# A change to a kernel

A Trainium2 kernel in Tile for eight cores. Each change is traced through the code before it is run; then its result is given, and at the end why.

## The inputs

From the reference program:

~~~python
D_MODEL = 1024
BATCH = 1
SEQ = 256
DEPTH = 1
MEM_LEN = 256
MOBA_HEADS = 8
MOBA_HEAD_DIM = 64
MOBA_BLOCK = 256
MOBA_TOPK = 3
MOBA_Q_CHUNK = 32
RET_HEADS = 4
RET_QK_DIM = 128
RET_V_DIM = 128
RET_CHUNK = 128
ROPE_BASE = 10000.0
MEM_HEADS = 4
MEM_HEAD_DIM = 128
REL_BUCKETS = 32
REL_MAX_DIST = 2048
D_FF = 2816
CONV_WIDTH = 3
EPS = 1e-6
NEG_INF = -1e30
MOBA_W = MOBA_HEADS * MOBA_HEAD_DIM
RET_QK_W = RET_HEADS * RET_QK_DIM
RET_V_W = RET_HEADS * RET_V_DIM
MEM_W = MEM_HEADS * MEM_HEAD_DIM
IN_SIZES = (MOBA_W, MOBA_W, MOBA_W, RET_QK_W, RET_QK_W, RET_V_W, RET_V_W, MEM_W, D_MODEL, D_MODEL, D_MODEL)
IN_SPLIT_AT = tuple(int(s) for s in np.cumsum(IN_SIZES)[:-1])
D_IN = int(sum(IN_SIZES))
kernel_name = "hybrid_moba_retention_memory_block"
_drawn_inputs = setup_float32
def setup_float32(seed: int = 0) -> dict:
    key = jax.random.key(0)
    ks = jax.random.split(key, 18)
    f32 = jnp.float32
    L = DEPTH
    def dense(k, shape, fan_in):
        return jax.random.normal(k, shape, f32) * fan_in ** -0.5
    def gain(k, shape):
        return 1.0 + 0.02 * jax.random.normal(k, shape, f32)
    return {
        "x": jax.random.normal(ks[0], (BATCH, SEQ, D_MODEL), f32),
        "mem": jax.random.normal(ks[1], (BATCH, MEM_LEN, D_MODEL), f32),
        "g_mix": gain(ks[2], (L, D_MODEL)),
        "w_in": dense(ks[3], (L, D_MODEL, D_IN), D_MODEL),
        "rel_bias": 0.5 * jax.random.normal(ks[4], (REL_BUCKETS, MOBA_HEADS), f32),
        "ret_gn_gain": gain(ks[5], (L, RET_V_W)),
        "g_mem": gain(ks[6], (L, D_MODEL)),
        "w_mem_kv": dense(ks[7], (L, D_MODEL, 2 * MEM_W), D_MODEL),
        "w_br_attn": dense(ks[8], (L, MOBA_W, D_MODEL), MOBA_W),
        "w_br_ret": dense(ks[9], (L, RET_V_W, D_MODEL), RET_V_W),
        "w_br_mem": dense(ks[10], (L, MEM_W, D_MODEL), MEM_W),
        "w_out": dense(ks[11], (L, D_MODEL, D_MODEL), D_MODEL),
        "g_ffn": gain(ks[12], (L, D_MODEL)),
        "w_up": dense(ks[13], (L, D_MODEL, 2 * D_FF), D_MODEL),
        "conv_w": dense(ks[14], (L, CONV_WIDTH, 2 * D_FF), CONV_WIDTH),
        "conv_b": 0.02 * jax.random.normal(ks[15], (L, 2 * D_FF), f32),
        "w_down": dense(ks[16], (L, D_FF, D_MODEL), D_FF),
        "g_final": gain(ks[17], (D_MODEL,)),
    }
def setup_float32(seed=0):
    import zlib
    import numpy as np
    out = dict(_drawn_inputs(seed))
    spreads = {}
    factors = {'g_mix': 3.677,
     'ret_gn_gain': 7.899,
     'g_mem': 8.0,
     'g_ffn': 13.132,
     'conv_b': 12.597,
     'g_final': 8.229,
     'rel_bias': 2.822}
    for name, (base, spread) in spreads.items():
        noise = np.random.default_rng([zlib.crc32(name.encode()), seed]).standard_normal(out[name].shape)
        drawn = base * np.exp(spread * noise) if base else spread * noise
        out[name] = jnp.asarray(drawn.astype(out[name].dtype))
    for name, factor in factors.items():
        out[name] = (out[name] * factor).astype(out[name].dtype)
    return out
def setup_inputs():
    return {k: jnp.asarray(v).astype(jnp.bfloat16) for k, v in setup_float32(0).items()}
~~~

## The kernel

This version passes the check below. Lines that stand in the diff are not repeated here, as marked.

~~~python
import math
import numpy as np
import ml_dtypes
import concourse.bass as bass
from concourse import mybir
BF = mybir.dt.bfloat16
F32 = mybir.dt.float32
AF = mybir.ActivationFunctionType
OP = mybir.AluOpType
AX = mybir.AxisListType
EPS = 1e-6
GROUP = [list(range(8))]
def input_shard_spec():
    r8 = ("core_a", "core_b", "hbm")
    return {
        "rel_bias": (None, r8),
        "w_br_attn": (None, None, r8),
        "w_br_ret": (None, None, r8),
        "w_br_mem": (None, None, r8),
        "w_out": (None, None, r8),
        "g_ffn": (None, r8),
        "w_down": (None, None, r8),
        "g_final": (r8,),
    }
def _bf(a):
    return np.ascontiguousarray(np.asarray(a, np.float32).astype(ml_dtypes.bfloat16))
def _constants():
    ident = np.eye(128, dtype=np.float32)
    half = 64
    inv = 10000.0 ** (-np.arange(half, dtype=np.float32) / half)
    ang = np.arange(256, dtype=np.float32)[:, None] * inv[None, :]
    cos, sin = np.cos(ang).T, np.sin(ang).T
    cos = np.concatenate([cos, cos], 0)
    sin = np.concatenate([sin, -sin], 0)
    rot = np.concatenate([cos, sin], 1)
    lg = np.log1p(-np.power(2.0, -5.0 - np.arange(4, dtype=np.float32)))
    j = np.arange(128)[:, None]
    i = np.arange(256)[None, :]
    dec = np.zeros((4, 128, 384), np.float32)
    for h in range(4):
        d0 = np.where(i >= j, np.exp(lg[h] * np.maximum(i - j, 0)), 0.0)
        d1 = np.where(i[:, :128] >= j, np.exp(lg[h] * np.maximum(i[:, :128] - j, 0)), 0.0)
        dec[h] = np.concatenate([d0, d1], 1) * (128 ** -0.5)
    onehot = np.zeros((33, 512), np.float32)
    for jj in range(511):
        d = jj - 255
        if d < 0:
            onehot[32, jj] = -1e30
            continue
        if d < 16:
            b = d
        else:
            b = 16 + int(np.float32(np.log(np.float32(d) / np.float32(16))) / np.float32(math.log(128.0)) * np.float32(16))
            b = min(b, 31)
        onehot[b, jj] = 1.0
    onehot[32, 511] = -1e30
    ident = np.concatenate([ident, ident[::-1]], 1)
    return _bf(ident), _bf(rot), _bf(dec), _bf(onehot)
def kernel(tc, ins, outs):
    nc = tc.nc
    out = outs[0]
    ident_np, rot_np, dec_np, onehot_np = _constants()
    ident_d = nc.inline_tensor(ident_np, "c_ident")
    rot_d = nc.inline_tensor(rot_np, "c_rot")
    dec_d = nc.inline_tensor(dec_np, "c_dec")
    onehot_d = nc.inline_tensor(onehot_np, "c_onehot")
    SYNC = mybir.DependencyInfo(mybir.DependencyClass.Sync, mybir.DependencyReason.DATA)
    def after(one, first):
        tc.add_manual_dep(one.ins, first.ins.name, SYNC)
    pid = nc.partition_id()
    is_ret = pid < 4
    role = pid // 4
    head = pid % 4
    w_in = ins["w_in"][0]
# ... lines 75 to 81 stand in the diff
        psm = st.enter_context(tc.psum_pool(name="psm", bufs=6))
        def T(shape, dt, name, pool=cp):
            return pool.tile(shape, dt, name=name)
        def PT(name):
            return pst.tile([128, 1024], BF, name=name, tag="tp")
        def PM(name):
            return psm.tile([128, 512], F32, name=name, tag="mm")
        relx = T([33, 1], BF, "relx")
        nc.vector.memset(relx[:], 1.0)
        warm = T([128, 128], BF, "warm")
        nc.vector.memset(warm[:], 0.0)
# ... lines 93 to 108 stand in the diff
            kw = {} if cond is None else dict(cond=cond)
            return nc.sync.dma_start(out=dst, in_=src, **kw)
        def pk(w):
            return w.rearrange("(p k) c -> p k c", k=8)
        wa = T([128, 8, 3, 64], BF, "wa")
        for s in range(3):
            wload(wa[:, :, s, :], pk(w_in[:, bass.ds(pid * 64 + 512 * s, 64)]))
        HALF = [slice(0, 128), slice(128, 256)]
        ya_all = T([128, 4, 256], BF, "ya_all")
        yr_all = T([128, 8, 256], BF, "yr_all")
        mg_all = [T([128, 8, 128], BF, f"mg_all{m}") for m in range(2)]
        h_all = [T([128, 8, 128], BF, f"h_all{m}") for m in range(2)]
        ss_all = [T([8, 128], F32, f"ss_all{m}") for m in range(2)]
        a_all = [[T([128, n, 128], BF, f"a_all{m}{i}") for i, n in enumerate((8, 8, 6))] for m in range(2)]
        f_all = [T([128, 8, 132], BF, f"f_all{m}") for m in range(2)]
        cc = st.enter_context(
            tc.collective(
                replica_groups=GROUP,
                shared_outs=[t[:] for t in (ya_all, yr_all, *mg_all, *h_all, *ss_all, *a_all[0], *a_all[1], *f_all)],
                sems=16,
            )
        )
        sems = list(cc.sems)
        def send(dst, src, pat, **sizes):
            s = sems.pop(0)
            inc = cc.remote_dma_broadcast_einops(dst, src, remote_sem=s, repeat=pat, sizes=sizes or None)
# ... lines 135 to 144 stand in the diff
            out=toep[:],
            in_=bass.AP(tensor=b0.tensor, offset=b0.offset + 128, ap=[list(b0.ap[0]), [1, 128], [1, 256]]),
        )
        m_sb = [T([128, 1024], BF, f"m{m}") for m in range(2)]
        m0_load = wload(m_sb[0][:], ins["mem"][0, 0:128, :], role)
        after(m0_load, brow_done)
        wload(m_sb[1][:], ins["mem"][0, 128:256, :], role)
        wload(gm[:, 1, :], ins["g_mem"][0].rearrange("(p k) -> p k", k=8))
        wq = T([128, 8, 128], BF, "wq")
        wload(wq[:], pk(w_in[:, bass.ds(pid * 128 + role * 1536 + 1536, 128)]))
        wkr = T([128, 8, 128], BF, "wkr")
        wvr = T([128, 8, 128], BF, "wvr")
        wgr = T([128, 8, 128], BF, "wgr")
        wkm = T([128, 8, 128], BF, "wkm")
# ... lines 159 to 197 stand in the diff
        def row_bcast(ps, col, nm):
# ... lines 199 to 217 stand in the diff
                            ident,
# ... lines 219 to 244 stand in the diff
        nc.vector.tensor_tensor(kT[:], qk[64:128, 0:256], xbc[64:128, :], OP.mult)
        va = T([128, 2, 64], BF, "va")
        vps = PM("vps")
        for m in range(2):
# ... lines 249 to 255 stand in the diff
                nc.vector.tensor_scalar(mx[:], mx[:], scale, None, OP.mult)
# ... lines 257 to 395 stand in the diff
        def uload(s, kk):
            return wload(
                wu[:, kk * 4 : kk * 4 + 4, s, :],
# ... lines 399 to 411 stand in the diff
        for m in range(2):
            pb = PM("pb")
            for h in range(4):
                nc.tensor.matmul(pb[:, 0:128], lhsT=wba[:, h, :], rhs=ya_all[:, h, HALF[m]], start=(h == 0), stop=(h == 3))
            for b in range(2):
                for r in range(4):
                    nc.tensor.matmul(
                        pb[:, b * 128 + 128 : b * 128 + 256], lhsT=wbr[:, b * 4 + r, :], rhs=yr_all[:, b * 4 + r, HALF[m]], start=(r == 0), stop=(r == 3)
                    )
            mp = wk.tile([128, 3, 128], F32, name="mp")
# ... lines 422 to 448 stand in the diff
            recv(mg_h[m])
            hp = PM("hp")
            nc.tensor.matmul(hp[:, 0:128], lhsT=xr[:, m, :], rhs=ident2[:], start=True, stop=False)
# ... lines 452 to 475 stand in the diff
            nc.vector.tensor_copy(ssr[:], ssp[0:1, 0:128])
            hnd, _ = send(ss_all[m][:], ssr[:], "R p f -> S (R p) f")
# ... lines 478 to 484 stand in the diff
            nc.tensor.matmul(sst[:, 0:1], lhsT=ss_all[m][:], rhs=ones8[:], start=True, stop=True)
# ... lines 486 to 536 stand in the diff
            hnd, _ = send(f_all[m][:], msg[:], "R p f -> S p R f")
            f_h.append(hnd)
        for m in range(2):
            recv(f_h[m])
            ssf = T([128, 1], F32, f"ssf{m}")
            nc.vector.reduce_sum(ssf[:], f_all[m][:, :, 128:130], axis=AX.XY)
            rsqrt_cols(ssf[:], ssf[:])
            o = T([128, 8, 128], BF, f"o{m}")
            nc.vector.tensor_scalar(o[:], f_all[m][:, :, 0:128], ssf[:], None, OP.mult)
            nc.sync.dma_start(out=out[0, HALF[m], :], in_=o[:].rearrange("p r c -> p (r c)"))
~~~

## The check

Each version is built for the chip and then run in the instruction-level simulator with its race detector on. The run must end, and the outputs must be finite and agree with the reference within bounds. A version can fail by a data race, a semaphore race, a deadlock, NaN or inf, wrong values, a read of memory that it has not written, or a refusal by the build. The simulator fills memory that was never written with NaN and refuses most reads of bytes that still belong to an earlier tile. Tile gives a tile its slot at its first write; tiles of one tag take their slots in the order in which the code first writes them, while other ready work may be reordered; a deadlock over slots is found when the kernel is built.

## Change 1, to the kernel above

~~~diff
--- before.py
+++ after.py
@@ -75,7 +75,7 @@
     w_kv = ins["w_mem_kv"][0]
     from contextlib import ExitStack
     with ExitStack() as st:
-        st.enter_context(tc.manual_schedule(engines={mybir.EngineType.SP}))
+        st.enter_context(tc.manual_schedule())
         cp = st.enter_context(tc.sbuf_pool(name="cp", bufs=1))
         wk = st.enter_context(tc.sbuf_pool(name="wk", bufs=2))
         pst = st.enter_context(tc.psum_pool(name="pst", bufs=2))
@@ -93,16 +93,18 @@
         wps = PM("wps")
         for _ in range(26):
             nc.tensor.matmul(wps[:, 0:128], lhsT=warm[:], rhs=warm[:], start=True, stop=True)
-        nc.scalar.dma_start(out=relx[0:32, :], in_=ins["rel_bias"][:, :])
-        oneh = T([33, 512], BF, "oneh")
-        nc.scalar.dma_start(out=oneh[:], in_=onehot_d[:])
-        x_sb = [T([128, 1024], BF, f"x{m}") for m in range(2)]
-        for m in range(2):
-            nc.sync.dma_start(out=x_sb[m][:], in_=ins["x"][0, m * 128 : (m + 1) * 128, :])
         idj = T([128, 256], BF, "idj")
         nc.scalar.dma_start(out=idj[:], in_=ident_d[:])
         ident = idj[:, 0:128]
         flip = idj[:, 128:256]
+        nc.gpsimd.dma_start(out=relx[0:32, :], in_=ins["rel_bias"][:, :])
+        oneh = T([33, 512], BF, "oneh")
+        nc.gpsimd.dma_start(out=oneh[:], in_=onehot_d[:])
+        hot = T([128, 1], F32, "hot")
+        nc.scalar.activation(hot[:], warm[:, 0:1], AF.Exp)
+        x_sb = [T([128, 1024], BF, f"x{m}") for m in range(2)]
+        for m in range(2):
+            nc.sync.dma_start(out=x_sb[m][:], in_=ins["x"][0, m * 128 : (m + 1) * 128, :])
         gm = T([128, 2, 8], BF, "gm")
         nc.sync.dma_start(out=gm[:, 0, :], in_=ins["g_mix"][0].rearrange("(p k) -> p k", k=8))
         def wload(dst, src, cond=None):
@@ -135,10 +137,24 @@
             return (s, inc, dst), cc.last_trigger
         def recv(h):
             cc.wait_inc(h[0], h[1], acquire=[h[2]])
+        onesb = T([128, 1], BF, "onesb")
+        nc.gpsimd.memset(onesb[:], 1.0)
+        mhalf = T([128, 2], F32, "mhalf")
+        nc.gpsimd.memset(mhalf[:], -0.5)
+        ones8 = T([8, 1], F32, "ones8")
+        nc.gpsimd.memset(ones8[:], 1.0)
+        onesq = T([128, 128], F32, "onesq")
+        nc.gpsimd.memset(onesq[:], 1.0)
+        ub = [[T([128, 258], BF, f"ub{s}{i}") for i in range(3)] for s in range(2)]
+        for s in range(2):
+            for i in range(3):
+                nc.gpsimd.memset(ub[s][i][:, 0:2], 0.0)
         bps = PM("bps")
         nc.tensor.matmul(bps[0:1, :], lhsT=relx[:], rhs=oneh[:], start=True, stop=True)
         brow = T([1, 512], BF, "brow")
         brow_done = nc.vector.tensor_copy(brow[:], bps[0:1, :])
+        ident32 = T([128, 128], F32, "ident32")
+        nc.gpsimd.tensor_copy(ident32[:], ident)
         toep = T([128, 256], BF, "toep")
         b0 = brow[:]
         nc.gpsimd.dma_start(
@@ -159,39 +175,34 @@
         wvm = T([128, 8, 128], BF, "wvm")
         rot = T([128, 512], BF, "rot")
         dec = T([128, 384], BF, "dec")
+        wload(rot[:], rot_d[:], is_ret)
         wload(wkr[:], pk(w_in[:, bass.ds(head * 128 + 2048, 128)]), is_ret)
         wload(wkm[:], pk(w_kv[:, bass.ds(head * 128, 128)]), role)
-        wload(rot[:], rot_d[:], is_ret)
         wload(wvr[:], pk(w_in[:, bass.ds(head * 128 + 2560, 128)]), is_ret)
         wload(wvm[:], pk(w_kv[:, bass.ds(head * 128 + 512, 128)]), role)
-        wload(dec[:], dec_d[bass.ds(head, 1), :, :].rearrange("o p f -> (o p) f"), is_ret)
-        wload(wgr[:], pk(w_in[:, bass.ds(head * 128 + 3072, 128)]), is_ret)
+        cw = T([8, 352], BF, "cw")
+        cwv = ins["conv_w"][0].rearrange("r (s c) -> s r c", s=2)
+        for s in range(2):
+            wload(cw[s * 3 : s * 3 + 3, :], cwv[s, :, bass.ds(pid * 352, 352)])
+        wload(cw[6:8, :], ins["conv_b"].rearrange("o (s c) -> (o s) c", s=2)[:, bass.ds(pid * 352, 352)])
         gn = T([128, 1], BF, "gn")
         wload(gn[:], ins["ret_gn_gain"][0][bass.ds(head * 128, 128)].rearrange("(p o) -> p o", o=1))
         gf = T([128, 1], BF, "gf")
         wload(gf[:], ins["g_ffn"][0].rearrange("(p o) -> p o", o=1))
+        wload(dec[:], dec_d[bass.ds(head, 1), :, :].rearrange("o p f -> (o p) f"), is_ret)
+        wload(wgr[:], pk(w_in[:, bass.ds(head * 128 + 3072, 128)]), is_ret)
         wz = T([128, 8, 3, 128], BF, "wz")
-        def zload(b):
-            return wload(wz[:, :, b, :], pk(w_in[:, bass.ds(pid * 128 + 4096 + 1024 * b, 128)]))
-        zload(0)
+        for b in range(3):
+            wload(wz[:, :, b, :], pk(w_in[:, bass.ds(pid * 128 + 4096 + 1024 * b, 128)]))
+        wba = T([128, 4, 128], BF, "wba")
+        wload(wba[:], ins["w_br_attn"][0].rearrange("(p h) c -> p h c", h=4))
+        wbr = T([128, 8, 128], BF, "wbr")
+        wload(wbr[:, 0:4, :], ins["w_br_ret"][0].rearrange("(h p) c -> p h c", p=128))
+        wload(wbr[:, 4:8, :], ins["w_br_mem"][0].rearrange("(h p) c -> p h c", p=128))
+        xr = T([128, 2, 128], BF, "xr")
+        wload(xr[:], ins["x"][0][:, bass.ds(pid * 128, 128)].rearrange("(m p) c -> p m c", p=128))
         gm32 = T([128, 2, 8], F32, "gm32")
         nc.vector.tensor_copy(gm32[:, 0, :], gm[:, 0, :])
-        ident32 = T([128, 128], F32, "ident32")
-        nc.gpsimd.tensor_copy(ident32[:], ident)
-        ident2 = T([128, 128], BF, "ident2")
-        nc.gpsimd.tensor_scalar(ident2[:], ident, 2.0, None, OP.mult)
-        onesb = T([128, 1], BF, "onesb")
-        nc.gpsimd.memset(onesb[:], 1.0)
-        mhalf = T([128, 2], F32, "mhalf")
-        nc.gpsimd.memset(mhalf[:], -0.5)
-        ones8 = T([8, 1], F32, "ones8")
-        nc.gpsimd.memset(ones8[:], 1.0)
-        onesq = T([128, 128], F32, "onesq")
-        nc.gpsimd.memset(onesq[:], 1.0)
-        ub = [[T([128, 258], BF, f"ub{s}{i}") for i in range(3)] for s in range(2)]
-        for s in range(2):
-            for i in range(3):
-                nc.gpsimd.memset(ub[s][i][:, 0:2], 0.0)
         def rsqrt_cols(dst, src):
             nc.gpsimd.tensor_scalar(dst, src, EPS, None, OP.add)
             nc.gpsimd.tensor_tensor(dst, dst, mhalf[:, 0 : src.shape[1]], OP.pow)
@@ -199,19 +210,21 @@
             dg = T([128, 128], F32, nm)
             nc.vector.tensor_scalar(dg[:], ident32[:], col, None, OP.mult)
             nc.tensor.matmul(ps, lhsT=onesq[:], rhs=dg[:], start=True, stop=True)
-        def norm_transpose(src, gi, nm):
-            dstT = T([128, 8, 256], BF, nm + "T")
+        def squares(src, nm):
             ss = T([128, 2], F32, nm + "ss")
             rs = T([128, 2], F32, nm + "rs")
             for m in range(2):
                 junk = wk.tile([128, 1024], BF, name="junk")
                 nc.scalar.activation(junk[:], src[m][:], AF.Square, scale=1.0 / 32.0, accum_out=ss[:, m : m + 1])
             rsqrt_cols(rs[:], ss[:])
+            return rs
+        def raw_transpose(src, gi, nm, on_act):
+            dstT = T([128, 8, 256], BF, nm + "T")
             for q in range(4):
                 tp = PT("tp")
-                for k2 in range(2):
-                    k = q * 2 + k2
-                    for m in range(2):
+                for m in range(2):
+                    for k2 in range(2):
+                        k = q * 2 + k2
                         nc.tensor.transpose(
                             tp[:, k2 * 256 + m * 128 : k2 * 256 + m * 128 + 128],
                             src[m][:].rearrange("t (p k) -> t k p", k=8)[:, k, :],
@@ -219,26 +232,30 @@
                         )
                 for k2 in range(2):
                     k = q * 2 + k2
-                    if k in (5, 7):
+                    if k in on_act:
                         nc.scalar.activation(dstT[:, k, :], tp[:, k2 * 256 : k2 * 256 + 256], AF.Copy, scale=gm32[:, gi, k : k + 1])
                     else:
                         nc.vector.tensor_scalar(dstT[:, k, :], tp[:, k2 * 256 : k2 * 256 + 256], gm32[:, gi, k : k + 1], None, OP.mult)
+            return dstT
+        def row_scale(rs, nm):
             rps = PM(nm + "rp")
             for m in range(2):
                 row_bcast(rps[:, HALF[m]], rs[:, m : m + 1], f"{nm}dg{m}")
             rbc = T([128, 256], F32, nm + "rbc")
             nc.scalar.activation(rbc[:], rps[:, 0:256], AF.Copy)
-            return dstT, rs, rbc
-        xT, xrs, xbc = norm_transpose(x_sb, 0, "x")
-        nc.vector.tensor_copy(gm32[:, 1, :], gm[:, 1, :])
+            return rbc
         def proj_T(ps, w, xt):
             for k in range(8):
                 nc.tensor.matmul(ps, lhsT=w(k), rhs=xt[:, k, :], start=(k == 0), stop=(k == 7))
         def proj_N(ps, w, xt, m):
             for k in range(8):
                 nc.tensor.matmul(ps, lhsT=xt[:, k, HALF[m]], rhs=w(k), start=(k == 0), stop=(k == 7))
+        xrs = squares(x_sb, "x")
+        xT = raw_transpose(x_sb, 0, "x", (5, 7))
+        nc.vector.tensor_copy(gm32[:, 1, :], gm[:, 1, :])
         qk = PM("qk")
         proj_T(qk[:, 0:256], lambda k: wa[:, k, 0:2, :], xT)
+        xbc = row_scale(xrs, "x")
         qT = T([64, 256], BF, "qT")
         kT = T([64, 256], BF, "kT")
         nc.vector.scalar_tensor_tensor(qT[:], qk[0:64, 0:256], 0.125, xbc[0:64, :], OP.mult, OP.mult)
@@ -249,7 +266,23 @@
             proj_N(vps[:, m * 64 : m * 64 + 64], lambda k: wa[:, k, 2, :], xT, m)
         for m in range(2):
             nc.scalar.activation(va[:, m, :], vps[:, m * 64 : m * 64 + 64], AF.Copy, scale=xrs[:, m : m + 1])
-        def softmax(ps, n, scale, dst, nm):
+        rq = PM("rq")
+        proj_T(rq[:, 0:256], lambda k: wq[:, k, :], xT)
+        gf32 = T([128, 1], F32, "gf32")
+        nc.gpsimd.tensor_scalar(gf32[:], gf[:], 0.5, None, OP.mult)
+        ident2 = T([128, 128], BF, "ident2")
+        nc.gpsimd.tensor_scalar(ident2[:], ident, 2.0, None, OP.mult)
+        pn = T([128, 384], BF, "pn")
+        sc = []
+        for m in range(2):
+            s = PM("s")
+            n = 128 * (m + 1)
+            nc.tensor.matmul(s[:, 0:n], lhsT=qT[:, HALF[m]], rhs=kT[:, 0:n], start=True, stop=False)
+            nc.tensor.matmul(s[:, 0:128], lhsT=toep[:, HALF[m]], rhs=flip, start=False, stop=(m == 0))
+            if m == 1:
+                nc.tensor.matmul(s[:, 128:256], lhsT=toep[:, 0:128], rhs=flip, start=False, stop=True)
+            sc.append(s)
+        def softmax_a(ps, n, scale, nm):
             mx = T([128, 1], F32, nm + "mx")
             nc.vector.reduce_max(mx[:], ps, axis=AX.X, negate=True)
             if scale is not None:
@@ -257,139 +290,158 @@
             sm = T([128, 1], F32, nm + "sm")
             p = T([128, n], BF, nm + "p")
             nc.scalar.activation(p[:], ps, AF.Exp, bias=mx[:], scale=1.0 if scale is None else scale, accum_out=sm[:])
+            return p, sm
+        def softmax_b(p, sm, dst):
             nc.vector.reciprocal(sm[:], sm[:])
             nc.vector.tensor_scalar(dst, p[:], sm[:], None, OP.mult)
-        pn = T([128, 384], BF, "pn")
-        for m in range(2):
-            s = PM("s")
-            n = 128 * (m + 1)
-            nc.tensor.matmul(s[:, 0:n], lhsT=qT[:, HALF[m]], rhs=kT[:, 0:n], start=True, stop=False)
-            nc.tensor.matmul(s[:, 0:128], lhsT=toep[:, HALF[m]], rhs=flip, start=False, stop=(m == 0))
-            if m == 1:
-                nc.tensor.matmul(s[:, 128:256], lhsT=toep[:, 0:128], rhs=flip, start=False, stop=True)
-            softmax(s[:, 0:n], n, None, pn[:, 0:128] if m == 0 else pn[:, 128:384], f"sa{m}")
         tpa = PT("tpa")
-        for b in range(3):
-            nc.tensor.transpose(tpa[:, b * 128 : b * 128 + 128], pn[:, b * 128 : b * 128 + 128], ident)
         pT = T([128, 384], BF, "pT")
-        nc.vector.tensor_copy(pT[:], tpa[:, 0:384])
-        yps = PM("yps")
-        nc.tensor.matmul(yps[0:64, 0:256], lhsT=va[:, 0, :], rhs=pT[:, 0:256], start=True, stop=False)
-        nc.tensor.matmul(yps[0:64, 128:256], lhsT=va[:, 1, :], rhs=pT[:, 256:384], start=False, stop=True)
         yaT = T([64, 256], BF, "yaT")
-        nc.vector.tensor_copy(yaT[:], yps[0:64, 0:256])
-        ya_h, ya_t = send(ya_all[:], yaT[:], "R (a h) f -> S (R a) h f", a=16, h=4)
-        z1 = zload(1)
-        after(z1, ya_t)
-        wba = T([128, 4, 128], BF, "wba")
-        wload(wba[:], ins["w_br_attn"][0].rearrange("(p h) c -> p h c", h=4))
-        xr = T([128, 2, 128], BF, "xr")
-        wload(xr[:], ins["x"][0][:, bass.ds(pid * 128, 128)].rearrange("(m p) c -> p m c", p=128))
-        gn32 = T([128, 1], F32, "gn32")
-        nc.gpsimd.tensor_scalar(gn32[:], gn[:], 0.5, None, OP.mult)
-        gf32 = T([128, 1], F32, "gf32")
-        nc.gpsimd.tensor_scalar(gf32[:], gf[:], 0.5, None, OP.mult)
         yT = T([128, 256], BF, "yT")
         qT2 = T([128, 512], BF, "qT2")
         vr = T([128, 2, 128], BF, "vr")
-        ps = PM("rqk")
-        proj_T(ps[:, 0:256], lambda k: wq[:, k, :], xT)
+        tz = T([128, 3, 256], BF, "tz")
+        def moba_max(m):
+            n = 128 * (m + 1)
+            return softmax_a(sc[m][:, 0:n], n, None, f"sa{m}")
+        def moba_pT():
+            for b in range(3):
+                nc.tensor.transpose(tpa[:, b * 128 : b * 128 + 128], pn[:, b * 128 : b * 128 + 128], ident)
+            nc.scalar.activation(pT[:], tpa[:, 0:384], AF.Copy)
+        def moba_y():
+            yps = PM("yps")
+            nc.tensor.matmul(yps[0:64, 0:256], lhsT=va[:, 0, :], rhs=pT[:, 0:256], start=True, stop=False)
+            nc.tensor.matmul(yps[0:64, 128:256], lhsT=va[:, 1, :], rhs=pT[:, 256:384], start=False, stop=True)
+            nc.scalar.activation(yaT[:], yps[0:64, 0:256], AF.Copy)
+        def z_proj(b):
+            zp = PM("zp")
+            proj_T(zp[:, 0:256], lambda k: wz[:, k, b, :], xT)
+            return zp
+        def z_gate(zp, b):
+            zs = wk.tile([128, 256], F32, name="zs")
+            nc.vector.tensor_tensor(zs[:], zp[:, 0:256], xbc[:], OP.mult)
+            nc.scalar.activation(tz[:, b, :], zs[:], AF.Tanh, scale=0.5)
         guard = tc.If(is_ret)
         with guard as arm:
+            gn32 = T([128, 1], F32, "gn32")
+            nc.gpsimd.tensor_scalar(gn32[:], gn[:], 0.5, None, OP.mult)
+            xh = T([128, 2], F32, "xh")
+            nc.gpsimd.tensor_scalar(xh[:], xrs[:], 0.5, None, OP.mult)
             rotx = T([128, 2, 256], F32, "rotx")
             for e in range(2):
-                nc.vector.tensor_tensor(rotx[:, e, :], rot[:, e * 256 : e * 256 + 256], xbc[:], OP.mult)
+                nc.gpsimd.tensor_tensor(rotx[:, e, :], rot[:, e * 256 : e * 256 + 256], xbc[:], OP.mult)
             t1 = T([128, 512], F32, "t1")
             t2 = T([128, 512], F32, "t2")
-            def rotary(e):
+            def rotary(ps, e):
                 c = slice(e * 256, e * 256 + 256)
-                nc.vector.tensor_tensor(t1[:, c], ps[:, c], rotx[:, 0, :], OP.mult)
-                nc.vector.tensor_tensor(t2[0:64, c], ps[64:128, c], rotx[64:128, 1, :], OP.mult)
-                nc.vector.tensor_tensor(t2[64:128, c], ps[0:64, c], rotx[0:64, 1, :], OP.mult)
+                p = ps[:, 0:256]
+                nc.vector.tensor_tensor(t1[:, c], p, rotx[:, 0, :], OP.mult)
+                nc.vector.tensor_tensor(t2[0:64, c], p[64:128, :], rotx[64:128, 1, :], OP.mult)
+                nc.vector.tensor_tensor(t2[64:128, c], p[0:64, :], rotx[0:64, 1, :], OP.mult)
                 nc.vector.tensor_tensor(qT2[:, c], t1[:, c], t2[:, c], OP.add)
-            rotary(0)
-            proj_T(ps[:, 256:512], lambda k: wkr[:, k, :], xT)
-            rotary(1)
+            e0 = moba_max(0)
+            e1 = moba_max(1)
+            rk = PM("rk")
+            proj_T(rk[:, 0:256], lambda k: wkr[:, k, :], xT)
+            softmax_b(*e0, pn[:, 0:128])
+            softmax_b(*e1, pn[:, 128:384])
+            moba_pT()
+            rotary(rq, 0)
             vps2 = PM("rv")
-            gps = PM("rg")
-            for m in range(2):
-                proj_N(vps2[:, m * 128 : m * 128 + 128], lambda k: wvr[:, k, :], xT, m)
-                nc.scalar.activation(vr[:, m, :], vps2[:, m * 128 : m * 128 + 128], AF.Copy, scale=xrs[:, m : m + 1])
+            for m in range(2):
+                proj_N(vps2[:, HALF[m]], lambda k: wvr[:, k, :], xT, m)
+            moba_y()
+            for m in range(2):
+                nc.scalar.activation(vr[:, m, :], vps2[:, HALF[m]], AF.Copy, scale=xrs[:, m : m + 1])
+            rotary(rk, 1)
             sp = PM("rs")
             nc.tensor.matmul(sp[:, 0:256], lhsT=qT2[:, 256:384], rhs=qT2[:, 0:256], start=True, stop=True)
             nc.tensor.matmul(sp[:, 256:384], lhsT=qT2[:, 384:512], rhs=qT2[:, 128:256], start=True, stop=True)
             sd = T([128, 384], BF, "sd")
             nc.vector.tensor_tensor(sd[:], sp[:, 0:384], dec[:], OP.mult)
+            gps = PM("rg")
+            for m in range(2):
+                proj_N(gps[:, HALF[m]], lambda k: wgr[:, k, :], xT, m)
             yp = PM("ryp")
             nc.tensor.matmul(yp[:, 0:128], lhsT=sd[:, 0:128], rhs=vr[:, 0, :], start=True, stop=True)
             nc.tensor.matmul(yp[:, 128:256], lhsT=sd[:, 128:256], rhs=vr[:, 0, :], start=True, stop=False)
             nc.tensor.matmul(yp[:, 128:256], lhsT=sd[:, 256:384], rhs=vr[:, 1, :], start=False, stop=True)
+            tg = T([128, 256], F32, "tg")
+            gg = T([128, 256], F32, "gg")
+            for m in range(2):
+                nc.scalar.activation(tg[:, HALF[m]], gps[:, HALF[m]], AF.Tanh, scale=xh[:, m : m + 1])
+            z0 = z_proj(0)
             mv = T([128, 2, 2], F32, "mv")
             for m in range(2):
                 bst = T([128, 6], F32, f"bst{m}")
-                nc.vector.bn_stats(bst[:], yp[:, m * 128 : m * 128 + 128])
+                nc.vector.bn_stats(bst[:], yp[:, HALF[m]])
                 nc.vector.bn_aggr(mv[:, m, :], bst[:])
             rsd = T([128, 2], F32, "rsd")
             rsqrt_cols(rsd[:], mv[:, :, 1])
             nc.gpsimd.tensor_tensor(rsd[:], rsd[:], xrs[:], OP.mult)
-            xh = T([128, 2], F32, "xh")
-            nc.vector.tensor_scalar(xh[:], xrs[:], 0.5, None, OP.mult)
+            for m in range(2):
+                nc.vector.scalar_tensor_tensor(gg[:, HALF[m]], tg[:, HALF[m]], 1.0, gps[:, HALF[m]], OP.add, OP.mult)
+            yc = T([128, 256], F32, "yc")
+            for m in range(2):
+                nc.vector.scalar_tensor_tensor(yc[:, HALF[m]], yp[:, HALF[m]], mv[:, m, 0:1], gg[:, HALF[m]], OP.subtract, OP.mult)
+            z_gate(z0, 0)
             tpr = PT("tpr")
-            tg = T([128, 256], F32, "tg")
-            gg = T([128, 256], F32, "gg")
-            for m in range(2):
-                sl = slice(m * 128, m * 128 + 128)
-                proj_N(gps[:, sl], lambda k: wgr[:, k, :], xT, m)
-                nc.scalar.activation(tg[:, sl], gps[:, sl], AF.Tanh, scale=xh[:, m : m + 1])
-                nc.vector.scalar_tensor_tensor(gg[:, sl], tg[:, sl], 1.0, gps[:, sl], OP.add, OP.mult)
-            for m in range(2):
-                sl = slice(m * 128, m * 128 + 128)
-                yn = T([128, 128], F32, f"yn{m}")
-                nc.vector.tensor_scalar(yn[:], yp[:, sl], mv[:, m, 0:1], rsd[:, m : m + 1], OP.subtract, OP.mult)
+            for m in range(2):
                 yg = T([128, 128], BF, f"yg{m}")
-                nc.vector.tensor_tensor(yg[:], yn[:], gg[:, sl], OP.mult)
-                nc.tensor.transpose(tpr[:, sl], yg[:], ident)
+                nc.vector.tensor_scalar(yg[:], yc[:, HALF[m]], rsd[:, m : m + 1], None, OP.mult)
+                nc.tensor.transpose(tpr[:, HALF[m]], yg[:], ident)
             nc.vector.tensor_scalar(yT[:], tpr[:, 0:256], gn32[:], None, OP.mult)
+            z1 = z_proj(1)
+            z_gate(z1, 1)
         with arm.Else():
-            mT, mrs, mbc = norm_transpose(m_sb, 1, "m")
-            nc.scalar.activation(qT2[:, 0:256], ps[:, 0:256], AF.Copy)
-            proj_T(ps[:, 256:512], lambda k: wkm[:, k, :], mT)
-            nc.vector.tensor_tensor(qT2[:, 256:512], ps[:, 256:512], mbc[:], OP.mult)
+            mrs = squares(m_sb, "m")
+            e0 = moba_max(0)
+            e1 = moba_max(1)
+            mT = raw_transpose(m_sb, 1, "m", (1, 3, 5, 7))
+            softmax_b(*e0, pn[:, 0:128])
+            softmax_b(*e1, pn[:, 128:384])
+            moba_pT()
+            mbc = row_scale(mrs, "m")
+            nc.vector.tensor_copy(qT2[:, 0:256], rq[:, 0:256])
+            rk = PM("rk")
+            proj_T(rk[:, 0:256], lambda k: wkm[:, k, :], mT)
+            moba_y()
+            nc.vector.tensor_tensor(qT2[:, 256:512], rk[:, 0:256], mbc[:], OP.mult)
             xsc = T([128, 2], F32, "xsc")
-            nc.vector.tensor_scalar(xsc[:], xrs[:], 128 ** -0.5, None, OP.mult)
+            nc.gpsimd.tensor_scalar(xsc[:], xrs[:], 128 ** -0.5, None, OP.mult)
             vps2 = PM("mv")
             for m in range(2):
-                proj_N(vps2[:, m * 128 : m * 128 + 128], lambda k: wvm[:, k, :], mT, m)
-                nc.scalar.activation(vr[:, m, :], vps2[:, m * 128 : m * 128 + 128], AF.Copy, scale=mrs[:, m : m + 1])
+                proj_N(vps2[:, HALF[m]], lambda k: wvm[:, k, :], mT, m)
             sp = PM("ms")
             pm = T([128, 2, 256], BF, "pm")
             for m in range(2):
-                nc.tensor.matmul(sp[:, m * 256 : m * 256 + 256], lhsT=qT2[:, m * 128 : m * 128 + 128], rhs=qT2[:, 256:512], start=True, stop=True)
-            for m in range(2):
-                softmax(sp[:, m * 256 : m * 256 + 256], 256, xsc[:, m : m + 1], pm[:, m, :], f"sm{m}")
+                nc.tensor.matmul(sp[:, m * 256 : m * 256 + 256], lhsT=qT2[:, HALF[m]], rhs=qT2[:, 256:512], start=True, stop=True)
+            es = [softmax_a(sp[:, m * 256 : m * 256 + 256], 256, xsc[:, m : m + 1], f"sm{m}") for m in range(2)]
+            for m in range(2):
+                nc.scalar.activation(vr[:, m, :], vps2[:, HALF[m]], AF.Copy, scale=mrs[:, m : m + 1])
+            z0 = z_proj(0)
+            for m in range(2):
+                softmax_b(*es[m], pm[:, m, :])
             tpm = PT("tpm")
-            for kt in range(2):
-                for m in range(2):
+            for m in range(2):
+                for kt in range(2):
                     nc.tensor.transpose(tpm[:, kt * 256 + m * 128 : kt * 256 + m * 128 + 128], pm[:, m, kt * 128 : kt * 128 + 128], ident)
             pmT = T([128, 512], BF, "pmT")
             nc.vector.tensor_copy(pmT[:], tpm[:, 0:512])
+            z_gate(z0, 0)
             yp = PM("myp")
             for kt in range(2):
                 nc.tensor.matmul(yp[:, 0:256], lhsT=vr[:, kt, :], rhs=pmT[:, kt * 256 : kt * 256 + 256], start=(kt == 0), stop=(kt == 1))
             nc.vector.tensor_copy(yT[:], yp[:, 0:256])
-        yr_h, yr_t = send(yr_all[:], yT[:], "R p f -> S p R f")
-        z2 = zload(2)
-        after(z2, yr_t)
-        wbr = T([128, 8, 128], BF, "wbr")
-        wload(wbr[:, 0:4, :], ins["w_br_ret"][0].rearrange("(h p) c -> p h c", p=128))
-        wload(wbr[:, 4:8, :], ins["w_br_mem"][0].rearrange("(h p) c -> p h c", p=128))
+            z1 = z_proj(1)
+            z_gate(z1, 1)
+        ya_h, _ = send(ya_all[:], yaT[:], "R (a h) f -> S (R a) h f", a=16, h=4)
+        yr_h, _ = send(yr_all[:], yT[:], "R p f -> S p R f")
+        tick = T([1, 1], BF, "tick")
+        heads_done = nc.vector.tensor_copy(tick[:], yT[0:1, 0:1])
         wo = T([128, 8, 128], BF, "wo")
-        wload(wo[:], ins["w_out"][0].rearrange("(p h) c -> p h c", h=8))
-        cw = T([8, 352], BF, "cw")
-        cwv = ins["conv_w"][0].rearrange("r (s c) -> s r c", s=2)
-        for s in range(2):
-            wload(cw[s * 3 : s * 3 + 3, :], cwv[s, :, bass.ds(pid * 352, 352)])
-        wload(cw[6:8, :], ins["conv_b"].rearrange("o (s c) -> (o s) c", s=2)[:, bass.ds(pid * 352, 352)])
+        wo_load = wload(wo[:], ins["w_out"][0].rearrange("(p h) c -> p h c", h=8))
+        after(wo_load, heads_done)
         gfin = T([128, 128], BF, "gfin")
         wload(gfin[:], ins["g_final"][:].rearrange("(o c) -> o c", o=1).to_broadcast([128, 128]))
         wu = T([128, 8, 2, 352], BF, "wu")
@@ -399,13 +451,23 @@
                 ins["w_up"][0][kk * 512 : kk * 512 + 512, bass.ds(pid * 352 + 2816 * s, 352)].rearrange("(k p) c -> p k c", p=128),
             )
         uload(0, 0)
-        tz = T([128, 3, 256], BF, "tz")
-        for b in range(3):
-            zp = PM("zp")
-            proj_T(zp[:, 0:256], lambda k: wz[:, k, b, :], xT)
-            zs = wk.tile([128, 256], F32, name="zs")
-            nc.vector.tensor_tensor(zs[:], zp[:, 0:256], xbc[:], OP.mult)
-            nc.scalar.activation(tz[:, b, :], zs[:], AF.Tanh, scale=0.5)
+        z2 = z_proj(2)
+        z_gate(z2, 2)
+        nc.scalar.activation(hot[:], warm[:, 0:1], AF.Gelu)
+        cps = PT("cps")
+        cws = T([128, 3, 8], F32, "cws")
+        diag = {}
+        for i in range(3):
+            n = 128 if i < 2 else 96
+            nc.tensor.transpose(cps[0:n, i * 8 : i * 8 + 8], cw[:, i * 128 : i * 128 + n], ident[0:8, 0:8])
+            nc.vector.tensor_copy(cws[0:n, i, :], cps[0:n, i * 8 : i * 8 + 8])
+            for s in range(2):
+                if s == 1 and i < 2:
+                    continue
+                for t in range(3):
+                    d = T([n, n], BF, f"dg{i}{s}{t}")
+                    nc.vector.tensor_scalar(d[:], ident[0:n, 0:n], cws[0:n, i, s * 3 + t : s * 3 + t + 1], None, OP.mult)
+                    diag[i, s, t] = d
         recv(ya_h)
         recv(yr_h)
         mg_h = []
@@ -422,27 +484,11 @@
             nc.vector.scalar_tensor_tensor(mp[:], tz[:, :, HALF[m]], 1.0, pb[:, 0:384].rearrange("p (b f) -> p b f", b=3), OP.add, OP.mult)
             nc.vector.tensor_tensor(mp[:, 0, :], mp[:, 0, :], mp[:, 1, :], OP.add)
             mg = T([128, 128], BF, f"mg{m}")
-            nc.vector.tensor_tensor(mg[:], mp[:, 0, :], mp[:, 2, :], OP.add)
-            hnd, trig = send(mg_all[m][:], mg[:], "R (a h) f -> S (R a) h f", a=16, h=8)
+            mg_done = nc.vector.tensor_tensor(mg[:], mp[:, 0, :], mp[:, 2, :], OP.add)
+            hnd, _ = send(mg_all[m][:], mg[:], "R (a h) f -> S (R a) h f", a=16, h=8)
             mg_h.append(hnd)
             u = uload(m, 1 - m)
-            after(u, trig)
-        cps = PT("cps")
-        cws = T([128, 3, 8], F32, "cws")
-        for i in range(3):
-            n = 128 if i < 2 else 96
-            nc.tensor.transpose(cps[0:n, i * 8 : i * 8 + 8], cw[:, i * 128 : i * 128 + n], ident[0:8, 0:8])
-            nc.vector.tensor_copy(cws[0:n, i, :], cps[0:n, i * 8 : i * 8 + 8])
-        diag = {}
-        for i in range(3):
-            n = 128 if i < 2 else 96
-            for s in range(2):
-                if s == 1 and i < 2:
-                    continue
-                for t in range(3):
-                    d = T([n, n], BF, f"dg{i}{s}{t}")
-                    nc.gpsimd.tensor_scalar(d[:], ident[0:n, 0:n], cws[0:n, i, s * 3 + t : s * 3 + t + 1], None, OP.mult)
-                    diag[i, s, t] = d
+            after(u, mg_done)
         hT = T([128, 256], BF, "hT")
         h_h, ss_h = [], []
         for m in range(2):
@@ -452,24 +498,23 @@
             for h in range(8):
                 nc.tensor.matmul(hp[:, 0:128], lhsT=wo[:, h, :], rhs=mg_all[m][:, h, :], start=False, stop=(h == 7))
             hg = T([128, 128], BF, f"hg{m}")
-            nc.vector.tensor_scalar(hg[:], hp[:, 0:128], gf32[:], None, OP.mult)
-            hnd, trig = send(h_all[m][:], hg[:], "R p f -> S p R f")
+            hg_done = nc.vector.tensor_scalar(hg[:], hp[:, 0:128], gf32[:], None, OP.mult)
+            hsq = T([128, 128], BF, f"hsq{m}")
+            nc.scalar.activation(hsq[:], hp[:, 0:128], AF.Square, scale=0.5 / 32.0)
+            hnd, _ = send(h_all[m][:], hg[:], "R p f -> S p R f")
             h_h.append(hnd)
             if m == 0:
                 u = uload(1, 1)
-                after(u, trig)
+                after(u, hg_done)
             else:
                 wd = T([128, 22, 128], BF, "wd")
                 wdv = ins["w_down"][0].rearrange("(r j) c -> r j c", j=352)
                 for i, n in enumerate((8, 8, 6)):
-                    for r in range(8):
-                        w = wload(
-                            wd[r * 16 : r * 16 + 16, i * 8 : i * 8 + n, :],
-                            wdv[r, i * 128 : i * 128 + 16 * n, :].rearrange("(a h) c -> a h c", h=n),
-                        )
-                        after(w, trig)
-            hsq = T([128, 128], BF, f"hsq{m}")
-            nc.scalar.activation(hsq[:], hp[:, 0:128], AF.Square, scale=0.5 / 32.0)
+                    w = wload(
+                        wd[:, i * 8 : i * 8 + n, :].rearrange("(r a) h c -> r a (h c)", r=8),
+                        wdv[:, i * 128 : i * 128 + 16 * n, :].rearrange("r (a h) c -> r a (h c)", h=n),
+                    )
+                    after(w, hg_done)
             ssp = PM("ssp")
             nc.tensor.matmul(ssp[0:1, 0:128], lhsT=onesb[:], rhs=hsq[:], start=True, stop=True)
             ssr = T([1, 128], F32, f"ssr{m}")
@@ -478,7 +523,9 @@
             ss_h.append(hnd)
             nc.scalar.activation(hT[:, HALF[m]], hp[:, 0:128], AF.Copy, scale=0.5)
         a_h = [[], []]
-        for m in range(2):
+        rstds = []
+        ups = {}
+        def ffn_stat(m):
             recv(h_h[m])
             recv(ss_h[m])
             sst = PM("sst")
@@ -486,51 +533,110 @@
             rs2 = T([128, 1], F32, f"rs2{m}")
             nc.vector.tensor_scalar(rs2[:], sst[:, 0:1], EPS, None, OP.add)
             nc.gpsimd.tensor_tensor(rs2[:], rs2[:], mhalf[:, 0:1], OP.pow)
+            return sst, rs2
+        def ffn_rstd(m, sst, rs2):
             row_bcast(sst[:, 128:256], rs2[:], f"hdg{m}")
             rstd = T([128, 128], F32, f"rstd{m}")
             nc.scalar.activation(rstd[:], sst[:, 128:256], AF.Copy)
+            return rstd
+        def ffn_up(m, i, s):
+            n = 128 if i < 2 else 96
+            up = PM("up")
+            for k in range(8):
+                nc.tensor.matmul(up[0:n, 0:128], lhsT=wu[:, k, s, i * 128 : i * 128 + n], rhs=h_all[m][:, k, :], start=(k == 0), stop=(k == 7))
+            ups[m, i, s] = up
+        def ffn_u(m, i, s, rstd):
+            n = 128 if i < 2 else 96
+            nc.vector.tensor_tensor(ub[s][i][0:n, m * 128 + 2 : m * 128 + 130], ups[m, i, s][0:n, 0:128], rstd[0:n, :], OP.mult)
+        def ffn_conv(m, i, s):
+            n = 128 if i < 2 else 96
+            u = ub[s][i]
             lo = m * 128
-            for i in range(3):
-                n = 128 if i < 2 else 96
-                conv = []
-                for s in range(2):
-                    up = PM("up")
-                    for k in range(8):
-                        nc.tensor.matmul(up[0:n, 0:128], lhsT=wu[:, k, s, i * 128 : i * 128 + n], rhs=h_all[m][:, k, :], start=(k == 0), stop=(k == 7))
-                    u = ub[s][i]
-                    nc.vector.tensor_tensor(u[0:n, lo + 2 : lo + 130], up[0:n, 0:128], rstd[0:n, :], OP.mult)
-                    if (i, s, 0) in diag:
-                        cv = up[0:n, 128:256]
-                        for t in range(3):
-                            nc.tensor.matmul(cv, lhsT=diag[i, s, t][:], rhs=u[0:n, lo + t : lo + t + 128], start=(t == 0), stop=(t == 2))
-                        conv.append(cv)
-                    else:
-                        c0 = wk.tile([128, 128], F32, name="c0")
-                        nc.scalar.activation(c0[0:n, :], u[0:n, lo : lo + 128], AF.Copy, scale=cws[0:n, i, s * 3 : s * 3 + 1])
-                        c1 = wk.tile([128, 128], F32, name="c1")
-                        nc.vector.scalar_tensor_tensor(c1[0:n, :], u[0:n, lo + 1 : lo + 129], cws[0:n, i, s * 3 + 1 : s * 3 + 2], c0[0:n, :], OP.mult, OP.add)
-                        c2 = wk.tile([128, 128], F32, name="c2")
-                        nc.vector.scalar_tensor_tensor(c2[0:n, :], u[0:n, lo + 2 : lo + 130], cws[0:n, i, s * 3 + 2 : s * 3 + 3], c1[0:n, :], OP.mult, OP.add)
-                        conv.append(c2[0:n, :])
-                ge = wk.tile([128, 128], F32, name="ge")
-                nc.scalar.activation(ge[0:n, :], conv[0], AF.Gelu, bias=cws[0:n, i, 6:7])
-                ac = T([n, 128], BF, f"ac{m}{i}")
-                nc.vector.scalar_tensor_tensor(ac[:], conv[1], cws[0:n, i, 7:8], ge[0:n, :], OP.add, OP.mult)
-                hnd, _ = send(a_all[m][i][:], ac[:], "R (a h) f -> S (R a) h f", a=16, h=n // 16)
-                a_h[m].append(hnd)
+            if (i, s, 0) in diag:
+                cv = ups[m, i, s][0:n, 128:256]
+                for t in range(3):
+                    nc.tensor.matmul(cv, lhsT=diag[i, s, t][:], rhs=u[0:n, lo + t : lo + t + 128], start=(t == 0), stop=(t == 2))
+                return cv
+            c0 = wk.tile([128, 128], F32, name="c0")
+            nc.scalar.activation(c0[0:n, :], u[0:n, lo : lo + 128], AF.Copy, scale=cws[0:n, i, s * 3 : s * 3 + 1])
+            c1 = wk.tile([128, 128], F32, name="c1")
+            nc.vector.scalar_tensor_tensor(c1[0:n, :], u[0:n, lo + 1 : lo + 129], cws[0:n, i, s * 3 + 1 : s * 3 + 2], c0[0:n, :], OP.mult, OP.add)
+            c2 = wk.tile([128, 128], F32, name="c2")
+            nc.vector.scalar_tensor_tensor(c2[0:n, :], u[0:n, lo + 2 : lo + 130], cws[0:n, i, s * 3 + 2 : s * 3 + 3], c1[0:n, :], OP.mult, OP.add)
+            return c2[0:n, :]
+        def ffn_act(m, i, cg, cu):
+            n = 128 if i < 2 else 96
+            ge = wk.tile([128, 128], F32, name="ge")
+            nc.scalar.activation(ge[0:n, :], cg, AF.Gelu, bias=cws[0:n, i, 6:7])
+            ac = T([n, 128], BF, f"ac{m}{i}")
+            nc.vector.scalar_tensor_tensor(ac[:], cu, cws[0:n, i, 7:8], ge[0:n, :], OP.add, OP.mult)
+            hnd, _ = send(a_all[m][i][:], ac[:], "R (a h) f -> S (R a) h f", a=16, h=n // 16)
+            a_h[m].append(hnd)
+        dps = [None, None]
+        def down(m, i):
+            if i == 0:
+                dps[m] = PM("dp")
+                nc.tensor.matmul(dps[m][:, 0:128], lhsT=hT[:, HALF[m]], rhs=ident, start=True, stop=False)
+            recv(a_h[m][i])
+            n = (8, 8, 6)[i]
+            for h in range(n):
+                nc.tensor.matmul(dps[m][:, 0:128], lhsT=a_all[m][i][:, h, :], rhs=wd[:, i * 8 + h, :], start=False, stop=(i == 2 and h == n - 1))
+        st0 = ffn_stat(0)
+        for i, s in ((0, 0), (0, 1), (1, 0), (1, 1)):
+            ffn_up(0, i, s)
+        r0 = ffn_rstd(0, *st0)
+        st1 = ffn_stat(1)
+        for i, s in ((0, 0), (0, 1), (1, 0), (1, 1)):
+            ffn_u(0, i, s, r0)
+        ffn_up(0, 2, 0)
+        cg = ffn_conv(0, 0, 0)
+        cu = ffn_conv(0, 0, 1)
+        ffn_act(0, 0, cg, cu)
+        r1 = ffn_rstd(1, *st1)
+        ffn_up(0, 2, 1)
+        ffn_u(0, 2, 0, r0)
+        ffn_u(0, 2, 1, r0)
+        cg = ffn_conv(0, 1, 0)
+        cu = ffn_conv(0, 1, 1)
+        ffn_act(0, 1, cg, cu)
+        ffn_up(1, 0, 0)
+        cg = ffn_conv(0, 2, 0)
+        cu = ffn_conv(0, 2, 1)
+        ffn_act(0, 2, cg, cu)
+        ffn_up(1, 0, 1)
+        ffn_u(1, 0, 0, r1)
+        ffn_u(1, 0, 1, r1)
+        ffn_up(1, 1, 0)
+        cg = ffn_conv(1, 0, 0)
+        cu = ffn_conv(1, 0, 1)
+        ffn_act(1, 0, cg, cu)
+        ffn_up(1, 1, 1)
+        ffn_u(1, 1, 0, r1)
+        ffn_u(1, 1, 1, r1)
+        ffn_up(1, 2, 0)
+        cg = ffn_conv(1, 1, 0)
+        cu = ffn_conv(1, 1, 1)
+        ffn_up(1, 2, 1)
+        ffn_u(1, 2, 0, r1)
+        ffn_u(1, 2, 1, r1)
+        ffn_act(1, 1, cg, cu)
+        down(0, 0)
+        cg = ffn_conv(1, 2, 0)
+        cu = ffn_conv(1, 2, 1)
+        ffn_act(1, 2, cg, cu)
+        down(0, 1)
+        down(0, 2)
         f_h = []
         for m in range(2):
-            dp = PM("dp")
-            nc.tensor.matmul(dp[:, 0:128], lhsT=hT[:, HALF[m]], rhs=ident, start=True, stop=False)
-            for i, n in enumerate((8, 8, 6)):
-                recv(a_h[m][i])
-                for h in range(n):
-                    nc.tensor.matmul(dp[:, 0:128], lhsT=a_all[m][i][:, h, :], rhs=wd[:, i * 8 + h, :], start=False, stop=(i == 2 and h == n - 1))
+            if m == 1:
+                for i in range(3):
+                    down(1, i)
+            dp = dps[m]
             msg = T([128, 132], BF, f"msg{m}")
             sq2 = T([128, 1], F32, f"sq2{m}")
             junk2 = wk.tile([128, 128], F32, name="junk2")
             nc.scalar.activation(junk2[:], dp[:, 0:128], AF.Square, scale=1.0 / 32.0, accum_out=sq2[:])
-            nc.vector.memset(msg[:, 130:132], 0.0)
+            nc.gpsimd.memset(msg[:, 130:132], 0.0)
             nc.vector.tensor_tensor(msg[:, 0:128], dp[:, 0:128], gfin[:], OP.mult)
             nc.vector.tensor_copy(msg[:, 128:129], sq2[:])
             nc.vector.tensor_tensor(msg[:, 129:130], sq2[:], msg[:, 128:129], OP.subtract)
~~~

### Trace

1. Hunks in order.
 - `manual_schedule()` now covers every engine.
 - Head loads: relx and oneh move to the gpsimd queue; new `hot` [128,1].
 - Memsets, `ub` and `ident32` move up.
 - Loads: rot moves first; cw, wbr and the last wz load move ahead of the branch.
 - `norm_transpose` splits into `squares`, `raw_transpose` and `row_scale`.
 - `softmax` splits into `_a` and `_b`; the score tiles `sc` are written before the branch and read in both arms.
 - Both arms are reordered and take z 0 and z 1; both sends move after the arms.
 - New `tick`; z 2, cws and diag precede `recv(ya_h)`.
 - `after` now hangs on compute instructions.
 - The wd load goes from 24 DMAs to 3.
 - The FFN is unrolled by hand over tag `mm`; `down` is interleaved; one memset moves to gpsimd.

2. Head. Does `hot` read unwritten bytes? It reads `warm[:, 0:1]`, and `nc.vector.memset(warm[:], 0.0)` stands above. relx is memset to 1.0 in full, then rows 0:32 are loaded; Tile orders the overlap, and row 32 keeps 1.0. brow needs relx and oneh, both early on gpsimd, ahead of the toep DMA that waits for brow. No loop.

3. Moved constants. `rsqrt_cols` reads mhalf, whose memset is now earlier. `row_bcast` reads ident32 and onesq, both written before `row_scale`. ident2 is written before its matmul on `hp`. gm32 column 0 is copied before xT, and column 1 before the memory transpose. gf32 is written before hg. gn32 and xh sit in the ret arm, their only user.

4. PSUM slots, tag `mm`, six banks. First writes run wps, bps, qk, xrp, vps, rq; s0 and s1 then take the slots of wps (no reader) and bps (read by brow). s0, s1 and rq are read in both arms, so could they be held through the first arm in trace order? Assume so: three slots remain. rk takes qk's, rv takes xrp's, rs takes vps's. rg can take rk's, because `rotary(rk, 1)` is above it. ryp takes rv's after the vr copies. zp0 takes rs's after sd. zp1 takes zp0's after `z_gate(z0, 0)`. Three suffice, even on the pessimistic reading.

5. The Else arm: mrp, rk, mv, then ms, zp0, myp, zp1. s0 and s1 end at `e0` and `e1`, rq at the qT2 copy, mrp at mbc, rk at the tensor_tensor before xsc. Every new tile finds a slot whose last reader is earlier in code.

6. Tag `tp`, two banks. tpa is first written in the ret arm and may stay held until the Else arm's `moba_pT`. The four `tp` tiles of the memory transpose would then share one slot. Each is evacuated by its ACT and Vector copies before the next is written, so one bank serves. tpr and tpm use it too.

7. Repeated names in cp with bufs=1, for m=0: sa0mx, sa0sm and sa0p occur in both arms. The first copies are last read by `softmax_b` in arm one, before the second copies are first written. zs in wk has two slots and short lives.

8. Operands in the arms. yc takes yp from PSUM with gg and mv from SBUF; gg takes tg from SBUF and gps from PSUM: one PSUM tensor each. rotx, xh and xsc on gpsimd read SBUF only. tg, mv and rsd are written before use. pn, pT, yaT, qT2, vr and yT are filled in each arm; tz planes 0 and 1 are too, and plane 2 after. Conditional rot, dec and wgr are read only in the ret arm, wkm and wvm only in the other.

9. Sends: ya, yr, mg 2, h 2, ss 2, a 6, f 2 make 16, equal to `sems=16`. All cores pop in one order, since both early sends are outside the arms. Can a receive block its own sender? `recv(mg_h[0])` follows both mg sends; `ffn_stat(0)` follows all h and ss sends; `down(0, 0)` follows the send of a(0,0), and `down(1, i)` follows all a sends. No receive precedes its send.

10. SP queue: `after(wo_load, heads_done)` waits for yT, whose inputs (wq, gn and the rest) are queued before wo. `after(u, mg_done)` needs wba, wbr, xr and z 2, also earlier. hg needs wo, earlier too. No cycle.

11. FFN slots: sst0 and four `up` tiles make five, sst1 six. up(0,2,0) needs one: sst0 ends at the `r0` copy, earlier. up(0,2,1) finds up(0,0,1) finished, since (0,1) has no diag entry. For m=1, up(1,0,0) finds up(0,1,0) released by `ffn_act(0, 1, ...)`. At dp0 only up(1,2,0) and up(1,2,1) are still needed. No shortage.

12. FFN data. `conv` starts a group in columns 128:256 of its up bank; that clears bits, while columns 0:128 are complete and already read by `ffn_u`. The m=1 convolution reads ub columns 128:258, with 128:130 written by m=0. c2 of (1,1,1) is used before a later c2 exists. sst column 0 is read before its second group, and data outlive cleared bits.

13. wd load. The destination `"(r a) h c -> r a (h c)"` has dims 8 by 16 by n·128; a steps one whole partition in a non-leading dim. The Trainium skill's DMA page says such a view mis-addresses because the partition comes from dim 0 alone. Is it that here? r steps 16 rows and a steps 1, so the two form the plain run of 128 partitions and a lowering that folds neighbouring dims keeps it legal. The source steps 352·128 and n·128 do not fold, so a copy carried as three dims would meet the rule. Indices agree: partition 16r+a holds rows r·352+i·128+a·n+h, as the 24 DMAs did. Which form is carried is not printed, so this remains a doubt.

14. Weighing: slots, sends and values close. The riskiest access is the wd destination; its addresses in tensor terms are exactly the old ones, and every `wd[:, i*8+h, :]` read is covered. Should it mis-address, unwritten wd rows would appear first as a bad read or NaN. The forecast is a pass, with that doubt priced in.

Verdict before the run: it passes the check (chance of passing: 62 in 100).

### Result

The version was refused by the build.

~~~text
bass_rust.AddressConflictError: PSUM address conflict at byte 0: <flattened_from_branch:tile_context_88_test_kernel:0:0:2048> (collapsed span of a nested block) overlaps tile tpa_353 [0:2048); writes=['I-393', 'I-394', 'I-395', 'I-557', 'I-558', 'I-559'], release=['I-1205'], and both can be live at once: neither is done with these bytes (a tile released, other memory past its last access) before every write of the other, as ordered by dependencies, and they are not in branches that exclude each other (end(pred) does not precede start(v)). Other memory read before any write counts as live from the program start. To fix, place one of them at other bytes, or, unless one is memory allocated before this TileContext began, make the later one's writes wait until the earlier one is done.
~~~

## Trying a fix

Bytes 0:2048 of PSUM hold one `tp` tile. `tpa_353` claims them; I-393 to I-395 and I-557 to I-559 fit the three transposes of `moba_pT()` in each arm, and I-1205 is its release. The other party is the collapsed span of a nested block, likely the Else arm's `tp` tiles. The change put `tpa = PT("tpa")` above `tc.If(is_ret)`, while its first write stands inside an arm. So one outer tile spans both arms, yet in Else the four `tp` tiles of `raw_transpose(m_sb, ...)` are written before it, and nothing ends either side before every write of the other. A repair can give each arm its own tile: `tpa` then belongs in `moba_pT()`, as `yps` is in `moba_y()`. No other printed PSUM tile has this slip: `rq` and `sc` are written before the branch, and `pT`, `yaT`, `pn`, `tz` own cp slots.

~~~diff
--- before.py
+++ after.py
@@ -295,5 +295,4 @@
             nc.vector.reciprocal(sm[:], sm[:])
             nc.vector.tensor_scalar(dst, p[:], sm[:], None, OP.mult)
-        tpa = PT("tpa")
         pT = T([128, 384], BF, "pT")
         yaT = T([64, 256], BF, "yaT")
@@ -306,4 +305,5 @@
             return softmax_a(sc[m][:, 0:n], n, None, f"sa{m}")
         def moba_pT():
+            tpa = PT("tpa")
             for b in range(3):
                 nc.tensor.transpose(tpa[:, b * 128 : b * 128 + 128], pn[:, b * 128 : b * 128 + 128], ident)
~~~

Each `tpa` is now created, written and read in one arm, so no outer tile spans the collapsed blocks. Tag `tp` suffices: two tiles in the ret arm; in Else every reader precedes the reuse in code. Tag `mm`, with `yps` counted and `rq`, `s0`, `s1` held throughout, still needs only the three remaining banks. The wd destination with partitions split in two dims stays the main hidden risk, besides space. Chance of passing: 66 in 100.

The patched version was refused by the build.

~~~text
ValueError: I-800: the build refuses the DMA traced at kernel.py:112. Dim 1 of its destination access pattern on wd_799, [[45056, 8], [2816, 16], [1, 1024]] ([step, count] in elements), steps 1 partition, but only dim 0's step may select partitions of SB. Step partitions in dim 0 only: reorder the other side of the copy instead, or issue one DMA for each step of dim 1.
~~~

### A second try, on top of the first

The first fault is gone: the address conflict over `tpa` no longer stops the build, and a fault that it hid now shows, the one doubted in step 13. The DMA is issued inside `wload`. A wd row has 22·128 = 2816 elements, so `(r a) h c -> r a (h c)` gives r a step of 16·2816 = 45056 with count 8 and a a step of 2816 with count 16; the run 8·128 = 1024 fits i = 0 and i = 1. Dim 1 thus steps one partition, and r and a are not folded. The change's merging of 24 loads into 3 set it off. Each r can go as its own DMA, a in dim 0. The i = 1 and i = 2 loads share the slip; no other printed load splits an SBUF partition dim.

~~~diff
--- before.py
+++ after.py
@@ -511,9 +511,10 @@
                 wdv = ins["w_down"][0].rearrange("(r j) c -> r j c", j=352)
                 for i, n in enumerate((8, 8, 6)):
-                    w = wload(
-                        wd[:, i * 8 : i * 8 + n, :].rearrange("(r a) h c -> r a (h c)", r=8),
-                        wdv[:, i * 128 : i * 128 + 16 * n, :].rearrange("r (a h) c -> r a (h c)", h=n),
-                    )
-                    after(w, hg_done)
+                    for r in range(8):
+                        w = wload(
+                            wd[r * 16 : r * 16 + 16, i * 8 : i * 8 + n, :],
+                            wdv[r, i * 128 : i * 128 + 16 * n, :].rearrange("(a h) c -> a h c", h=n),
+                        )
+                        after(w, hg_done)
             ssp = PM("ssp")
             nc.tensor.matmul(ssp[0:1, 0:128], lhsT=onesb[:], rhs=hsq[:], start=True, stop=True)
~~~

Each destination now steps 2816 per partition in dim 0 alone, and partition 16r+a gets the same rows as before, in the form that the passing kernel used. All 24 loads stay on the SP queue and keep `after(w, hg_done)`, whose inputs are queued earlier, so no cycle arises. A race or a wrong value that both refusals hid remains possible, because neither refused version ran. Chance of passing: 77 in 100.

The patched version passed the check.

The run confirms both repairs for the check: the address conflict and the refusal of the wd view are gone. It does not show each hunk to be needed, and the patched version was not run on a chip. The patch cures both faults for the check and adds no order. It gives up one part of the change, the merged wd loads, which are 24 DMAs again; their wait on `hg_done` stays. The first try says that the change put `tpa = PT("tpa")` above `tc.If(is_ret)`; that line stood above it already, and what the change did was to move the writes and the copy of `tpa` into the arms. No other printed place needs mending.

## Why change 1 failed

The rule is the one that the message prints: overlapping memory must be done before every write of the other, or lie in excluding branches. A tile written in both arms is excluded from neither. Before the change, `tpa` was written and copied out above `tc.If`, so it was done before any arm's tile of tag `tp`.

The second fault has its own rule. On the SBUF side of a DMA only dim 0 of the access pattern may select partitions; the build states it, and the DMA page of the Trainium skill says that later steps are applied inside a partition's row. Two dims that together walk all 128 partitions in order are not exempt. Before the change each value of r had its own DMA over 16 partitions, with the partition in dim 0.

On a chip. The build refuses this version, so no program exists and nothing reaches a chip.

The trace in hindsight. Step 6 went wrong. It saw that `tpa` "may stay held until the Else arm's `moba_pT`", then let the other `tp` tiles use the second bank and closed with "tpr and tpm use it too". It counted slots along one order of events and never asked whether one tile written in two arms can share a tag with tiles local to those arms. The bank that the builder gives `tpa` is not in the code, but the straddling lifetime can be read there.

Step 13 named the second fault and left it as a doubt. The steps that it computed were right; that a lowering might fold r and a did not come true. Step 14 then weighed the view as a likely pass and expected any failure to appear as a bad read or NaN, whereas the build refuses it. Its statement that the slots close falls with step 6. The patched version does not carry that view.

Other slips did not decide the result. Steps 4 and 5 left out `yps`, a tile of tag `mm` that `moba_y()` writes in each arm. Its copy into `yaT` stands above the next new tile, `rs` in the first arm and `mv` in the second, so the slots still suffice. Step 1 says that both sends move after the arms, but the diff shows the `yr` send already there; only the `ya` send moves. Step 7 has `softmax_b` as the last reader of all three names, but `sa0mx` is last read by the Exp in `softmax_a`, which is still earlier than its second copy. Step 10 lists `xr` among the inputs of `mg_done`, but `xr` is first read in the matmul on `hp`. The count of 16 sends against `sems=16` in step 9 holds.

To carry over. When a change moves a tile's writes into both arms of `tc.If`, check where the tile is created: a tile created outside and written in each arm is excluded from neither, so it can collide with arm-local tiles of the same small PSUM tag. When a change merges DMAs, check that only dim 0 on the SBUF side steps partitions, and do not count on neighbouring dims being folded.
